# A change to a kernel

A Trainium2 kernel in Tile for eight cores. Each change is traced through the code before it is run; then its result is given, and at the end why.

## The inputs

From the reference program:

~~~python
D_MODEL = 1024
BATCH = 1
SEQ = 512
DEPTH = 2
GRID_W = 64
CTX_LEN = 256
N_MOD = 9
EPS = 1e-6
D_FF = int(round(8 * D_MODEL / 3 / 256)) * 256
HEAD_DIM = 64
GROUP_WIDTH = D_MODEL // 4
MIX_WIDTH = 4 * GROUP_WIDTH
RET_HEADS = GROUP_WIDTH // HEAD_DIM
RET_QK_DIM = HEAD_DIM
RET_V_DIM = HEAD_DIM
RET_CHUNK = 128
RET_THETA = 10000.0
FNET_GROUPS = GROUP_WIDTH // HEAD_DIM
FNET_GROUP_DIM = HEAD_DIM
ATT_Q_HEADS = GROUP_WIDTH // HEAD_DIM
ATT_KV_HEADS = ATT_Q_HEADS // 2
ATT_GROUP = ATT_Q_HEADS // ATT_KV_HEADS
ATT_QBLOCK = 128
ROPE_THETA = 10000.0
GM_GROUPS = GROUP_WIDTH // HEAD_DIM
GM_GROUP_DIM = HEAD_DIM
GM_CHUNK = 128
PROJ_WIDTHS = (RET_HEADS * RET_QK_DIM, RET_HEADS * RET_QK_DIM, RET_HEADS * RET_V_DIM, RET_HEADS * RET_V_DIM,
               FNET_GROUPS * FNET_GROUP_DIM,
               ATT_Q_HEADS * HEAD_DIM, ATT_KV_HEADS * HEAD_DIM, ATT_KV_HEADS * HEAD_DIM,
               GM_GROUPS * GM_GROUP_DIM, GM_GROUPS * GM_GROUP_DIM)
~~~

The reference program's inputs, by name, type and shape, before any split over the cores:

~~~text
x: bfloat16 [1, 512, 1024]
c: bfloat16 [1, 1024]
ctx: bfloat16 [1, 256, 1024]
c_ctx: bfloat16 [1024]
ada_w: bfloat16 [2, 1024, 9216]
ada_b: bfloat16 [2, 9216]
norm_ffn1: bfloat16 [2, 1024]
ffn1_w_gu: bfloat16 [2, 1024, 5632]
ffn1_w_down: bfloat16 [2, 2816, 1024]
norm_mix: bfloat16 [2, 1024]
w_in: bfloat16 [2, 1024, 2304]
ret_log_decay_fwd: bfloat16 [2, 4]
ret_log_decay_bwd: bfloat16 [2, 4]
ret_norm: bfloat16 [2, 256]
att_q_norm: bfloat16 [2, 64]
att_k_norm: bfloat16 [2, 64]
gmlp_norm: bfloat16 [2, 256]
gmlp_w_s: bfloat16 [2, 4, 128, 128]
gmlp_b_s: bfloat16 [2, 4, 128]
w_out: bfloat16 [2, 1024, 1024]
norm_ffn2: bfloat16 [2, 1024]
ffn2_w_gu: bfloat16 [2, 1024, 5632]
ffn2_w_down: bfloat16 [2, 2816, 1024]
final_norm: bfloat16 [1024]
~~~

## The kernel

This version passes the check below. Parts that the changes do not touch are left out, as marked.

~~~python
from collections import deque
import numpy as np
import ml_dtypes
import concourse.bass as bass
import concourse.tile as tile
from concourse import mybir
from concourse.masks import make_identity
F32 = mybir.dt.float32
BF = mybir.dt.bfloat16
ALU = mybir.AluOpType
AF = mybir.ActivationFunctionType
AX = mybir.AxisListType
# ... lines 13 to 38 left out
def _tables():
# ... lines 40 to 56 left out
    kk = np.stack([kc, ks], 1)
    qc = np.concatenate([rc * f(0.125), ac], -1).reshape(6, 128, 128).transpose(1, 0, 2)
    qs = np.concatenate([rs * f(0.125), as_], -1).reshape(6, 128, 128).transpose(1, 0, 2)
    qq = np.stack([np.stack([t[:, [s, 2 + 2 * s, 3 + 2 * s]] for t in (qc, qs)], 1) for s in range(2)])
# ... lines 61 to 65 left out
    for s in range(2):
        sl = slice(256 * s, 256 * s + 256)
        t = np.concatenate([np.cos(ang[:, sl]), np.sin(ang[:, sl])], 1)
        dl.append(t.reshape(4, 128, 512).transpose(1, 0, 2))
        sl = slice(128 * s, 128 * s + 128)
        t = np.concatenate([np.cos(angc[:, sl]), np.sin(angc[:, sl])], 1)
        dc.append(t.reshape(2, 128, 256).transpose(1, 0, 2))
    d = np.arange(64, dtype=np.float64)
    angd = 2 * np.pi * np.outer(d, d) / 64
    cd = np.stack([np.cos(angd) / np.sqrt(512 * 64.0), -np.sin(angd) / np.sqrt(512 * 64.0),
                   np.cos(angd) / np.sqrt(256 * 64.0), -np.sin(angd) / np.sqrt(256 * 64.0)], 1)
    bf = ml_dtypes.bfloat16
    return dict(
        kk=np.ascontiguousarray(kk.reshape(128, 1536), f),
        qq=np.ascontiguousarray(qq.reshape(2, 128, 768), f),
# ... lines 81 to 83 left out
        so=np.stack([np.zeros((128, 1), f), np.full((128, 1), 256, f)]),
    )
def kernel(tc: tile.TileContext, ins: dict, outs: list) -> None:
    from contextlib import ExitStack
    with ExitStack() as es:
        _build(tc, ins, outs, es)
def _build(tc, ins, outs, es):
    nc = tc.nc
    V, S, P, T, Y = nc.vector, nc.scalar, nc.gpsimd, nc.tensor, nc.sync
    tabs = {k: nc.inline_tensor(v, name="tab_" + k) for k, v in _tables().items()}
    cst = es.enter_context(tc.sbuf_pool(name="cst", bufs=1))
    wts = es.enter_context(tc.sbuf_pool(name="wts", bufs=1))
    wk = es.enter_context(tc.sbuf_pool(name="wk", bufs=2))
    psp = es.enter_context(tc.psum_pool(name="psp", bufs=1))
    def bank(tag="mm", bufs=5, dt=F32, n=512):
        return psp.tile([128, n], dt, name="ps_" + tag, tag=tag, bufs=bufs)
    def small(dt=F32, n=512):
        return bank("sm", 3, dt, n)
    pid = Y.partition_id()
    hd = pid // 2
    sd = pid % 2
    pid_v = V.partition_id()
    sd_v = pid_v % 2
    sd_t = T.partition_id() % 2
    xt = wk.tile([128, 4, 128], BF, name="xt", tag="xt", bufs=1)
# ... lines 109 to 114 stand in the diff
    so = cst.tile([128, 1], F32, name="so")
    S.dma_start(out=rowsA[2:10, :], in_=ins["c"][0].rearrange("(k p) -> k p", p=128))
    S.dma_start(out=rowsA[10:18, :], in_=ins["c_ctx"].rearrange("(k p) -> k p", p=128))
    S.dma_start(out=rowsA[0:2, :], in_=ins["norm_ffn1"][:, :])
    S.dma_start(out=ct[:], in_=ins["ctx"][0].rearrange("(t p) d -> p t d", p=128))
    for j, nm in enumerate(("ret_log_decay_fwd", "ret_log_decay_bwd")):
        S.dma_start(out=lgb[:, 2 * j : 2 * j + 2], in_=ins[nm].rearrange("l a -> a l").broadcast_to([128, 2]))
    S.dma_start(out=xt[:], in_=ins["x"][0].rearrange("(t p) d -> p t d", p=128))
    loads = deque()
    loaded = set()
    issued = []
    def pace(dma, after):
        if after is not None:
            tc.add_manual_dep(dma.ins, after.ins.name, mybir.DependencyInfo(mybir.DependencyClass.Sync, mybir.DependencyReason.DATA), reason="paced load")
    def pump(after=None):
        key, us, fn = loads.popleft()
        dma = fn()
        if after is not None:
            pace(dma, after)
        if us >= 0.1:
            ahead = us
            for prev, cost in reversed(issued):
                ahead += cost
                if ahead > WINDOW[0] and len(issued) > 5:
                    pace(dma, prev)
                    break
            issued.append((dma, us))
        if all(k != key for k, _, _ in loads):
            loaded.add(key)
    def need(*keys):
        for key in keys:
            while key not in loaded:
                pump()
    def mm(out, lhsT, rhs, start, stop):
        T.matmul(out, lhsT=lhsT, rhs=rhs, start=start, stop=stop)
    def later(key, us, out, in_):
        loads.append((key, us, lambda: Y.dma_start(out=out, in_=in_)))
    ada = {}
    def ada_own(i):
        ada[i] = wk.tile([128, 8, 128], BF, name=f"ada_{i}", tag=f"recL{i}", bufs=1)
        src = ins["ada_w"][0].rearrange("(k p) f -> p k f", p=128)
        later(f"ada_{i}", 1.4, ada[i][:], src[:, :, bass.ds(pid * 128 + 1024 * i, 128)])
    wgu, wdn = {}, {}
    def load_ffn(l, w):
        gu = ins[f"ffn{w}_w_gu"][l].rearrange("(k p) f -> p k f", p=128)
        dn = ins[f"ffn{w}_w_down"][l]
        key = f"gu{l}{w}"
        def tile_first(ab, k0, cell):
            def go():
                if (l, w) not in wgu:
                    wgu[l, w] = wts.tile([128, 2, 8, FC], BF, name=f"wgu{l}{w}", tag="wgu", bufs=2)
                return Y.dma_start(out=wgu[l, w][:, ab, k0 : k0 + 4], in_=gu[:, k0 : k0 + 4, bass.ds(pid * FC + D_FF * ab, FC)])
            return go
        for ab in range(2):
            for k0 in (0, 4):
                loads.append((key, 1.1, tile_first(ab, k0, None)))
        def dn_a():
            wdn[l, w] = wts.tile([128, 3, 1024], BF, name=f"wdn{l}{w}", tag="wdn", bufs=2)
            return Y.dma_start(out=wdn[l, w][:, 0:2, :], in_=dn[0:256].rearrange("(k p) f -> p k f", p=128))
        loads.append((f"dn{l}{w}", 1.6, dn_a))
        loads.append((f"dn{l}{w}", 0.6, lambda: Y.dma_start(out=wdn[l, w][0:96, 2, :], in_=dn[256:352])))
    adaf = {0: [None] * 3, 1: [None] * 3}
    def load_ada(l):
        src = ins["ada_w"][l].rearrange("(k p) f -> p k f", p=128)
        def piece(j, k0):
            def go():
                if l == 0 and j == 2:
                    t = wk.tile([128, 4, 384], BF, name=f"adaf{l}{j}", tag="smrl" if k0 else "pTl", bufs=1)
                else:
                    t = wts.tile([128, 4, 384], BF, name=f"adaf{l}{j}", tag="adaf", bufs=4)
                if k0 == 0:
                    adaf[l][j] = []
                adaf[l][j].append(t)
                return Y.dma_start(out=t[:], in_=src[:, k0 : k0 + 4, bass.ds(pid * 1152 + 384 * j, 384)])
            return go
        for j in range(3):
            for k0 in (0, 4):
                loads.append((f"adaf{l}{j}", 1.2, piece(j, k0)))
    win_k, win_q, wout = {}, {}, {}
    def load_win(l):
        wi = ins["w_in"][l].rearrange("(k p) f -> p k f", p=128)
        kv = pid // 4
# ... lines 197 to 199 left out
        for key, d, tag, n, off in ((f"wink{l}", win_k, "wink", 320, offs), (f"winq{l}", win_q, "winq", 512, offq)):
            def go(j, o, d=d, tag=tag, n=n):
                def f():
                    if j == 0:
                        d[l] = wts.tile([128, 8, n], BF, name=f"{tag}{l}", tag=tag)
                    return Y.dma_start(out=d[l][:, :, 64 * j : 64 * j + 64], in_=wi[:, :, bass.ds(o, 64)])
                return f
            for j, o in enumerate(off):
                loads.append((key, 0.73, go(j, o)))
    def load_wout(l):
        w = wts.tile([128, 4, 2, 128], BF, name=f"wout{l}", tag=f"wout{l}")
        src = ins["w_out"][l].rearrange("(g h p) d -> g p h d", g=4, p=64)
        for j, (top, bot) in enumerate(((0, 3), (1, 2))):
            later(f"wout{l}", 0.37, w[0:64, :, j, :], src[top])
            later(f"wout{l}", 0.37, w[64:128, :, j, :], src[bot])
        wout[l] = w
    def load_rows():
        for l in range(2):
            later("rowsB", 0.05, rowsB[9 * l : 9 * l + 9, :], ins["ada_b"][l : l + 1, bass.ds(pid * 1152, 1152)].rearrange("a (j p) -> (a j) p", p=128))
        later("rowsB", 0.05, rowsB[18:20, :], ins["norm_mix"][:, :])
# ... lines 220 to 236 stand in the diff
    V.tensor_copy(out=idb[:], in_=idf[:])
    ones = cst.tile([128, 1], BF, name="ones")
# ... lines 239 to 251 stand in the diff
            inc = cc.remote_dma_broadcast_einops(dst, src, remote_sem=cc.sems[0], repeat=pat)
            cc.wait_inc(cc.sems[0], inc, acquire=[dst])
    def alltoall(dst, src, stream):
        with tc.collective(replica_groups=GROUPS, shared_outs=[dst], sems=1, stream=stream) as cc:
            inc = cc.remote_dma_broadcast_einops(dst, src, remote_sem=cc.sems[0], rearrange="R p S f -> S p R f")
            cc.wait_inc(cc.sems[0], inc, acquire=[dst])
    rp = small(BF, 1024)
    T.transpose(rp[:, 0:32], rowsA[:], idb[0:32, 0:32])
# ... lines 260 to 270 stand in the diff
        G1[l] = cst.tile([128, 3, 2], F32, name=f"g1{l}")
        gate[l] = cst.tile([128, 3, 2], F32, name=f"gate{l}")
        shb[l] = cst.tile([128, 3, 8, 2], BF, name=f"shb{l}")
    g1first = cst.tile([128, 2], F32, name="g1first")
    shfirst = cst.tile([128, 8, 2], BF, name="shfirst")
    def ada_first(i):
        if f"ada_{i}" not in loaded:
            pump()
        ps = small()
        for k in range(8):
# ... lines 281 to 291 stand in the diff
        for j in range(9):
            need(f"adaf{l}{j // 3}")
            for k in range(8):
                mm(ps[:, 2 * j : 2 * j + 2], lhsT=adaf[l][j // 3][k // 4][:, k % 4, 128 * (j % 3) : 128 * (j % 3) + 128], rhs=cs[:, :, k], start=(k == 0), stop=(k == 7))
            if j % 3 == 2 and j < 8:
                yield
        am = wk.tile([128, 9, 2], F32, name="am", tag="am", bufs=1)
        V.tensor_tensor(
            out=am[:], in0=ps[:, 0:18].rearrange("p (a b) -> p a b", b=2),
            in1=rTB[:, 9 * l : 9 * l + 9].unsqueeze(2).broadcast_to([128, 9, 2]), op=ALU.add,
        )
        ag = wk.tile([128, 8, 18], F32, name="ag", tag="ag", bufs=1)
        gather(ag[:], am[:].rearrange("p a b -> p (a b)"), "A")
        yield
        gv = ag[:].rearrange("p r (j c) -> p (r j) c", c=2)
        V.tensor_copy(out=mod[l][:].unsqueeze(2), in_=gv.rearrange("p (i k) c -> p i k c", k=8)[:, :, bass.ds(pid_v, 1), :])
        V.tensor_copy(out=shb[l][:], in_=gv.rearrange("p (w g) c -> p w g c", w=3)[:, :, 0:8, :])
        for w, col in ((0, None), (1, 18), (2, 20)):
            nrm = rTA[:, l : l + 1] if w == 0 else rTB[:, col + l : col + l + 1]
            V.tensor_scalar(out=G1[l][:, w, :], in0=mod[l][:, 3 * w + 1, :], scalar1=1.0, scalar2=nrm, op0=ALU.add, op1=ALU.mult)
            V.tensor_scalar(out=gate[l][:, w, :], in0=mod[l][:, 3 * w + 2, :], scalar1=(1.0 if w == 1 else 0.5), scalar2=None, op0=ALU.mult)
    cond = {"C": 1, "L0": 0, "L1": 0}
    h = {c: cst.tile([128, 256], F32, name="h" + c) for c in ("C", "L0", "L1")}
    def load_h(c, src):
        tp = small(BF, 1024)
        for j in range(2):
            T.transpose(tp[:, j * 128 : j * 128 + 128], src[:, j, :], idb[:])
        V.tensor_copy(out=h[c][:], in_=tp[:, 0:256])
# ... lines 320 to 322 left out
    NGF = {"C": ngf[:, 0], "L0": ngf[:, 1], "L1": ngf[:, 2]}
    NG = {"C": ngb[:, 0], "L0": ngb[:, 1], "L1": ngb[:, 2]}
    rtok = cst.tile([128, 3, 2], F32, name="rtok")
    CI = {"C": 0, "L0": 1, "L1": 2}
    sqs, nns = {}, {}
    def pay_a(c, g1):
        n = wk.tile([128, NW], F32, name="nn", tag="nn" + c, bufs=1)
        sq = wk.tile([128, 256], BF, name="sq", tag="sq")
        S.activation(out=sq[:], in_=h[c][:], func=AF.Square)
        last = V.tensor_scalar(out=n[:].bitcast(BF)[:, 0:256], in0=h[c][:], scalar1=g1, scalar2=None, op0=ALU.mult)
        sqs[c], nns[c] = sq, n
        return last
    def sumsq(c, dst):
        ps = small()
        for j in range(2):
            mm(ps[:, j : j + 1], lhsT=sqs[c][:, j * 128 : j * 128 + 128], rhs=ones[:], start=True, stop=True)
        V.tensor_copy(out=dst, in_=ps[:, 0:2])
# ... lines 340 to 346 left out
        V.tensor_reduce(out=tot[:], in_=NGF[c][:, :, 128:130].rearrange("p r j -> p j r"), axis=AX.X, op=ALU.add)
        rstd(tot[:], 2, 1.0 / 1024, dst)
    def rms(c):
        rms_total(c, rtok[:, CI[c], :])
    biasf = {}
    def bias_ffn(l, w, sh):
        need(f"gu{l}{w}")
        ps = small()
        b = cst.tile([128, 3, 2, 2], F32, name=f"bias{l}{w}", tag="biasf", bufs=2)
        for m in range(3):
            sz = FSZ[m]
            for ab in range(2):
                o = 4 * m + 2 * ab
                for k in range(8):
                    mm(ps[0:sz, o : o + 2], lhsT=wgu[l, w][:, ab, k, 128 * m : 128 * m + sz], rhs=sh[:, k, :], start=(k == 0), stop=(k == 7))
        V.tensor_copy(out=b[:, 0:2].rearrange("p a b c -> p (a b c)"), in_=ps[:, 0:8])
        V.tensor_copy(out=b[0:96, 2].rearrange("p b c -> p (b c)"), in_=ps[0:96, 8:12])
        biasf[l, w] = b
    bmk = cst.tile([128, 2, 320], F32, name="bmk")
    bmq = cst.tile([128, 2, 512], F32, name="bmq")
    def bias_mix(l):
        for cn in range(2):
# ... lines 369 to 442 left out
        ps = small()
        for r in range(8):
            mm(ps[:, 0:256], lhsT=idb[:], rhs=recs[c][:, r, :], start=(r == 0), stop=(r == 7))
        V.scalar_tensor_tensor(out=h[c][:], in0=ps[:, 0:256], scalar=gate[l][:, wi, cond[c] : cond[c] + 1], in1=h[c][:], op0=ALU.mult, op1=ALU.add)
# ... lines 447 to 449 left out
    kk = cst.tile([128, 2, 6, 128], F32, name="kk")
    qq = cst.tile([128, 2, 3, 128], F32, name="qq")
# ... lines 452 to 454 left out
    gn = cst.tile([128, 4, 2, 64], BF, name="gn")
# ... lines 456 to 470 left out
        V.tensor_copy(out=rTB[:], in_=tp[:, 0:32])
    LW = 640
    gmask = {}
    def decay_masks():
        scratch = wk.tile([128, 3, LW], F32, name="it", tag="mgl", bufs=1)
        it = scratch[:, 2].bitcast(mybir.dt.int32)
        P.iota(it, pattern=[[1, LW]], base=-384, channel_multiplier=-1)
        V.tensor_copy(out=lgf[:, 0:4], in_=lgb[:])
        V.tensor_scalar(out=lgf[:, 4:6], in0=lgb[:, 2:4], scalar1=-1.0, scalar2=None, op0=ALU.mult)
        sh = wk.tile([128, 4], F32, name="sh", tag="sh", bufs=1)
        V.tensor_copy(out=sh[:, 0:1], in_=so[:])
        V.tensor_scalar(out=sh[:, 1:2], in0=so[:], scalar1=0.5, scalar2=None, op0=ALU.mult)
        V.tensor_scalar(out=sh[:, 2:3], in0=so[:], scalar1=256.0, scalar2=None, op0=ALU.add)
        V.tensor_scalar(out=sh[:, 3:4], in0=so[:], scalar1=-1.0, scalar2=512.0, op0=ALU.mult, op1=ALU.add)
        V.tensor_scalar(out=lgf[:, 6:8], in0=lgf[:, 0:2], scalar1=sh[:, 2:3], scalar2=None, op0=ALU.mult)
        V.tensor_scalar(out=lgf[:, 8:10], in0=lgf[:, 2:4], scalar1=sh[:, 3:4], scalar2=None, op0=ALU.mult)
# ... lines 487 to 490 left out
        def both(src, n, off, dsts):
            pn = scratch
            eq = wk.tile([128, LW], BF, name="deq", tag="deq", bufs=1)
            V.tensor_scalar(out=pn[:, 0, 0:n], in0=src, scalar1=off, scalar2=0.0, op0=ALU.add, op1=ALU.max)
            V.tensor_scalar(out=pn[:, 1, 0:n], in0=src, scalar1=off, scalar2=0.0, op0=ALU.add, op1=ALU.min)
            aa = []
            for l, dst in dsts:
                a = wk.tile([128, LW], F32, name="dma", tag="on", bufs=1) if l == 0 else wk.tile([128, LW], F32, name="dmz", tag="qa", bufs=1)
                S.mul(out=a[:, 0:n], in_=pn[:, 0, 0:n], mul=lgf[:, l : l + 1])
                aa.append(a)
            V.tensor_scalar(out=eq[:, 0:n], in0=src, scalar1=off, scalar2=0.0, op0=ALU.add, op1=ALU.is_equal)
            for (l, dst), a in zip(dsts, aa):
                V.scalar_tensor_tensor(out=a[:, 0:n], in0=pn[:, 1, 0:n], scalar=lgf[:, 4 + l : 5 + l], in1=a[:, 0:n], op0=ALU.mult, op1=ALU.add)
                S.activation(out=dst, in_=a[:, 0:n], func=AF.Exp)
            for (l, dst), a in zip(dsts, aa):
                V.tensor_tensor(out=dst, in0=dst, in1=eq[:, 0:n], op=ALU.add)
        both(it, LW, sh[:, 0:1], [(l, gmask["l", l][:]) for l in range(2)])
        yield
        both(it[:, 256:512], 256, sh[:, 1:2], [(0, gmask["c", 0][:])])
        for l in range(2):
            b = wk.tile([128, 2, 384], F32, name="dmb", tag="on", bufs=1)
            S.activation(out=b[:, 0], in_=it[:, 256:640], func=AF.Exp, scale=lgf[:, l : l + 1], bias=lgf[:, 6 + l : 7 + l])
            S.activation(out=b[:, 1], in_=it[:, 256:640], func=AF.Exp, scale=lgf[:, 4 + l : 5 + l], bias=lgf[:, 8 + l : 9 + l])
            V.tensor_tensor(out=gmask["x", l][:], in0=b[:, 0], in1=b[:, 1], op=ALU.add)
        yield
    def spatial_T():
        need("wsr")
        for ll in range(2):
            tp = small(BF, 1024)
            T.transpose(tp[:, 0:128], wsr[:, ll, :], idb[:])
            V.tensor_copy(out=wsT[:, ll, :], in_=tp[:, 0:128])
    kg = cst.tile([128, 2, 6, 64], F32, name="kg")
    qg = cst.tile([128, 2, 3, 64], F32, name="qg")
    def gains(l):
        need("gn", "kk", "qq")
        for out, tab, a, n in ((kg, kk, 1, 6), (qg, qq, 0, 3)):
            g = gn[:, a, l, :]
            P.tensor_tensor(out=out[:, 0], in0=tab[:, 0, :, 64:128], in1=g.unsqueeze(1).broadcast_to([128, n, 64]), op=ALU.mult)
            for u in range(2):
                P.tensor_tensor(
# ... lines 531 to 549 stand in the diff
        for t in range(nt):
            V.scalar_tensor_tensor(out=lo[:, t], in0=src[:, t], scalar=r[:, t : t + 1], in1=hi[:, t], op0=ALU.mult, op1=ALU.subtract)
    def touch(func):
        S.activation(out=junk1[:], in_=mhalf[:, 0:1], func=func)
    junk1 = cst.tile([128, 1], F32, name="junk1")
    def att_rms(srcs):
        q = wk.tile([128, 2], F32, name="arq", tag="arq")
# ... lines 557 to 568 stand in the diff
        ncol = 256 if (l == 1 and ci == 0) else 320
        ps = []
        for t in range(2):
            ps.append(bank())
            for k in range(8):
                mm(ps[t][:, 0:ncol], lhsT=ng[:, k, 128 * t : 128 * t + 128], rhs=win_k[l][:, k, 0:ncol], start=(k == 0), stop=(k == 7))
            yield
# ... lines 576 to 589 stand in the diff
        for t in range(2):
            T.transpose(tp[:, 128 * t : 128 * t + 128], kb[:, t, 0:128], idb[:])
            T.transpose(tp[0:64, 256 + 128 * t : 384 + 128 * t], kb[:, t, 128:192], idb[:])
        S.copy(out=KA[ci][:], in_=tp[:, 0:256])
        V.tensor_copy(out=KR[ci][:], in_=tp[0:64, 256:512])
    mixed = {}
    def mix_own(l, lat):
        need("qq", "dft", f"winq{l}")
        nt = 2 if lat else 1
        nq = 128 * nt
        cn = 0 if lat else 1
        tag = "l" if lat else "c"
        own = wk.tile([128, 2], F32, name="own", tag="own")
        if lat:
            V.tensor_copy(out=own[:].unsqueeze(1), in_=rtok[:, bass.ds(sd_v + 1, 1), :])
        else:
            V.tensor_copy(out=own[:, 0:1], in_=rtok[:, 0, bass.ds(sd_v, 1)])
        qf = wk.tile([128, nt, 512], F32, name="qf", tag="on" if lat else "onc", bufs=1)
        sg = wk.tile([128, 2, 64], F32, name="sg", tag="sg")
        gu = wk.tile([128, nt, 320], F32, name="gu", tag="qa" if lat else "qac", bufs=1)
        pq = []
        yield 0
        for t in range(nt):
            pq.append(bank())
            for k in range(8):
                if lat:
                    lhsT = ngb[:, bass.ds(sd_t + 1, 1), k, 128 * t : 128 * t + 128].rearrange("p a t -> p (a t)")
                else:
                    lhsT = ngb[:, 0, k, bass.ds(sd_t * 128, 128)]
                mm(pq[t][:], lhsT=lhsT, rhs=win_q[l][:, k, :], start=(k == 0), stop=(k == 7))
# ... lines 620 to 629 stand in the diff
                split(at, r, qb[:, :, 0:64], qb[:, :, 192:256], nt)
# ... lines 631 to 637 stand in the diff
            for t in range(nt):
# ... lines 639 to 644 stand in the diff
        gmv = wk.tile([128, 2, 2], F32, name="gmv", tag="gmv")
        for t in range(nt):
            V.bn_stats(out=gst[:, t, :], in_=gu[:, t, 64:320])
# ... lines 648 to 658 stand in the diff
        pe_ = wk.tile([128, nt, 768 if lat else 256], BF, name="pe", tag="pe" + tag, bufs=1)
        dg = wk.tile([128, 2, 128], BF, name="dg", tag="dg")
        for t in range(nt):
            groups = [(0, [0])] + ([(256, [1, 2])] if lat else [])
            sc, mx = [], wk.tile([128, 4], F32, name="mx", tag="mx")
            for gi, (off, cis) in enumerate(groups):
                ps = bank()
                for j, ci in enumerate(cis):
                    o = ps[:, 256 * j : 256 * j + 256]
                    mm(o, lhsT=qT[:, 0, 128 * t : 128 * t + 128], rhs=KA[ci][:], start=True, stop=False)
                    mm(o, lhsT=qT[64:128, 1, 128 * t : 128 * t + 128], rhs=KA[ci][64:128, :], start=False, stop=True)
                V.tensor_reduce(out=mx[:, gi : gi + 1], in_=ps[:, 0 : 256 * len(cis)], axis=AX.X, op=ALU.max)
                sc.append((off, 256 * len(cis), ps))
            if lat:
                V.tensor_scalar(out=mx[:, 2:3], in0=mx[:, 0:1], scalar1=mx[:, 1:2], scalar2=-0.125, op0=ALU.max, op1=ALU.mult)
            else:
                V.tensor_scalar(out=mx[:, 2:3], in0=mx[:, 0:1], scalar1=-0.125, scalar2=None, op0=ALU.mult)
            sm = wk.tile([128, 4], F32, name="smx", tag="smx")
            for gi, (off, n, ps) in enumerate(sc):
                S.activation(out=pe_[:, t, off : off + n], in_=ps[:, 0:n], func=AF.Exp, scale=0.125, bias=mx[:, 2:3], accum_out=sm[:, gi : gi + 1])
            sc_sm = sm
            mixed["sm", t] = sc_sm
        cis = [1, 2] if lat else [0]
        tab = dftl if lat else dftc
        ps = bank()
        for j, ci in enumerate(cis):
            for t in range(2):
# ... lines 686 to 693 stand in the diff
            for t in range(2):
                if ci == 0:
                    m = gmask["x" if lat else "c", l][:, 128 - 128 * t : 128 - 128 * t + nq]
                else:
# ... lines 698 to 712 stand in the diff
        for t in range(nt):
            for i, (ci, kt) in enumerate(keys):
                mm(ps[:, 64 * t : 64 * t + 64], lhsT=sm_r[:, i, 128 * t : 128 * t + 128], rhs=VT[ci][:, kt, 0:64], start=(i == 0), stop=(i == nk - 1))
        rst = wk.tile([128, 2, 6], F32, name="rst", tag="rst")
        rmv = wk.tile([128, 2, 2], F32, name="rmv", tag="rmv")
        for t in range(nt):
            V.bn_stats(out=rst[:, t, :], in_=ps[:, 64 * t : 64 * t + 64])
        for t in range(nt):
            V.bn_aggr(out=rmv[:, t, :], in_=rst[:, t, :])
        rr = rstd(rmv[:, 0:nt, 1], nt, 1.0)
        pT = wk.tile([128, 6 if lat else 2, nq], BF, name="pT", tag="pT" + tag, bufs=1)
        for i0 in range(0, nk, 2):
            pp = bank()
            for i in range(2):
                for t in range(nt):
                    mm(pp[:, nq * i + 128 * t : nq * i + 128 * t + 128], lhsT=pe_[:, t, 128 * (i0 + i) : 128 * (i0 + i) + 128], rhs=dg[:, t, :], start=True, stop=True)
            src = pp[:, 0 : 2 * nq].rearrange("p (a b) -> p a b", a=2)
            if i0 == 2:
                V.tensor_copy(out=pT[:, i0 : i0 + 2, 0:nq], in_=src)
            else:
                S.copy(out=pT[:, i0 : i0 + 2, 0:nq], in_=src)
        ro = wk.tile([128, 2, 64], F32, name="ro", tag="ro")
        for t in range(nt):
            V.tensor_scalar(out=ro[:, t, :], in0=ps[:, 64 * t : 64 * t + 64], scalar1=rmv[:, t, 0:1], scalar2=rr[:, t : t + 1], op0=ALU.subtract, op1=ALU.mult)
        V.tensor_tensor(out=oa[:, 0:nt, 0:64], in0=ro[:, 0:nt], in1=sg[:, 0:nt], op=ALU.mult)
        pay_ = wk.tile([128, 2, nq], BF, name="pay" + tag, tag="pay" + tag, bufs=1)
        ps = bank()
        cdo = 0 if lat else 2
        mm(ps[0:64, 0:nq], lhsT=cd[:, cdo, :], rhs=fa[:, 0:nq], start=True, stop=False)
        mm(ps[0:64, 0:nq], lhsT=cd[:, cdo + 1, :], rhs=fa[:, nq : 2 * nq], start=False, stop=True)
        yield 1
        for i, (ci, kt) in enumerate(keys):
            mm(ps[64:128, 0:nq], lhsT=VT[ci][:, kt, 64:128], rhs=pT[:, i, 0:nq], start=(i == 0), stop=(i == nk - 1))
        S.copy(out=pay_[:, 1, :], in_=ps[:, 0:nq])
        tp = small(BF, 1024)
        for t in range(nt):
            T.transpose(tp[:, 128 * t : 128 * t + 128], oa[:, t, :], idb[:])
        V.tensor_copy(out=pay_[:, 0, :], in_=tp[:, 0:nq])
        all_ = wk.tile([128, 8, 2 * nq], BF, name="mg" + tag, tag="mgl" if lat else "recC", bufs=1)
        gather(all_[:], pay_[:].rearrange("p a b -> p (a b)"), "M" + tag)
        mixed[tag] = all_
    def mix_out(l, c):
        all_ = mixed["c" if c == "C" else "l"]
        need(f"wout{l}")
        ps = bank()
        nq, halves = (128, (0, 1)) if c == "C" else (256, (CI[c] - 1,))
# ... lines 759 to 764 left out
        V.scalar_tensor_tensor(out=h[c][:], in0=ps[:, 0:256], scalar=gate[l][:, 1, cond[c] : cond[c] + 1], in1=h[c][:], op0=ALU.mult, op1=ALU.add)
    def run(g):
        for _ in g:
            pass
    class Fill:
        def __init__(self, *gens):
            self.gens = deque(gens)
        def step(self, n=1):
            while n > 0 and self.gens:
                got = next(self.gens[0], self)
                if got is self:
                    self.gens.popleft()
                else:
                    n -= 1
        def step1(self):
            if next(self.gens[0], self) is self:
                self.gens.popleft()
        def all(self):
            while self.gens:
                self.step()
    def weave(g, fill):
        for n in g:
            fill.step(1 if n is None else n)
    def one(f, *a):
        f(*a)
        yield
# ... lines 791 to 807 stand in the diff
        load_ffn(0, 2)
        load_wout(0)
        load_ada(1)
        load_ffn(1, 1)
        load_win(1)
        load_wout(1)
        load_ffn(1, 2)
        mk = decay_masks()
        next(mk)
        rms("C")
        need("adaf02")
        u = Fill(up("C", 0, 1, lambda: bias_ffn(0, 1, shfirst[:])))
        u.step(3)
        rms("L0")
        u.all()
        need("winq0")
        u = Fill(up("L0", 0, 1))
        u.step(3)
        rms("L1")
        rows_b()
        u.all()
        run(down("C", 0, 1))
        touch(AF.Exp)
# ... lines 831 to 837 stand in the diff
        u = Fill(up("L1", 0, 1))
        u.step(2)
        a0.step(2)
        need("dn02")
        u.step(2)
        a0.all()
# ... lines 844 to 849 stand in the diff
        d.step(2)
        pay_b("C")
        d.all()
        need("adaf11")
        bm = Fill(bias_mix(0))
        bm.step(1)
        fin("L0", 0, 1)
        pay_a("L0", g1_of("L0", 0, 1))
        bm.step(1)
        pay_b("L0")
        bm.step(1)
        rms("C")
        fin("L1", 0, 1)
        pay_a("L1", g1_of("L1", 0, 1))
        bm.all()
# ... lines 865 to 909 stand in the diff
        f = Fill(up("C", 0, 2), down("C", 0, 2))
        f.step(3)
        for c in ("L0", "L1"):
            mix_out(0, c)
            pay_a(c, g1_of(c, 0, 2))
            f.step(1)
            pay_b(c)
        f.step(1)
        rms("L0")
        f.all()
        bias_ffn(1, 1, shb[1][:, 0])
        u = Fill(up("L0", 0, 2))
        u.step(3)
        rms("L1")
        u.all()
        u = Fill(up("L1", 0, 2))
        u.step(1)
        fin("C", 0, 2)
        pay_a("C", g1_of("C", 1, 0))
        u.step(2)
        pay_b("C")
        u.all()
        need("dn11", "wout1")
        run(down("L0", 0, 2))
        rms("C")
        f = Fill(up("C", 1, 1), down("C", 1, 1))
        run(down("L1", 0, 2))
        need("dn12")
        f.step(3)
        fin("L0", 0, 2)
        pay_a("L0", g1_of("L0", 1, 0))
        f.step(1)
        pay_b("L0")
        f.step(1)
        fin("L1", 0, 2)
        pay_a("L1", g1_of("L1", 1, 0))
        f.step(1)
        pay_b("L1")
        f.step(2)
        rms("L0")
        f.all()
        u = Fill(up("L0", 1, 1))
        u.step(4)
        rms("L1")
        u.all()
        u = Fill(up("L1", 1, 1))
        u.step(1)
        fin("C", 1, 1)
        pay_a("C", g1_of("C", 1, 1))
        u.step(2)
        pay_b("C")
        u.all()
        run(down("L0", 1, 1))
        run(down("L1", 1, 1))
        rms("C")
        bm = Fill(bias_mix(1))
        bm.step(1)
        fin("L0", 1, 1)
        pay_a("L0", g1_of("L0", 1, 1))
        bm.step(1)
        pay_b("L0")
        bm.all()
        fin("L1", 1, 1)
        pay_a("L1", g1_of("L1", 1, 1))
        k = Fill(kv_a("C", 1))
        k.step(1)
        pay_b("L1")
        k.all()
        rms("L0")
        bias_ffn(1, 2, shb[1][:, 2])
        k0 = Fill(kv_a("L0", 1))
        k0.step(2)
# ... lines 982 to 996 stand in the diff
            mix_out(1, c)
            pay_a(c, g1_of(c, 1, 2))
            pay_b(c)
        rms("L0")
        u = Fill(up("L0", 1, 2))
        u.step(3)
        rms("L1")
        u.all()
        run(up("L1", 1, 2))
        run(down("L0", 1, 2))
        run(down("L1", 1, 2))
        for i, c in enumerate(("L0", "L1")):
# ... lines 1009 to 1012 left out
            V.tensor_scalar(out=n[:], in0=h[c][:], scalar1=rTB[:, 22:23], scalar2=None, op0=ALU.mult)
            tp = small()
            for t in range(2):
                T.transpose(tp[:, 128 * t : 128 * t + 128], n[:, 128 * t : 128 * t + 128], idf[:])
# ... lines 1017 to 1020 left out
        for i, c in enumerate(("L0", "L1")):
# ... lines 1022 to 1024 left out
            for t in range(2):
                fo = wk.tile([128, 8, 128], BF, name="fout", tag="ft")
                src = og[:, :, 128 * t : 128 * t + 128]
                if t == 0:
                    V.tensor_scalar(out=fo[:], in0=src, scalar1=rf[:, 0:1], scalar2=None, op0=ALU.mult)
                else:
                    S.mul(out=fo[:], in_=src, mul=rf[:, 1:2])
# ... lines 1032 to 1035 left out
~~~

## The check

Each version is built for the chip and then run in the instruction-level simulator with its race detector on. The run must end, and the outputs must be finite and agree with the reference within bounds. A version can fail by a data race, a semaphore race, a deadlock, NaN or inf, wrong values, a read of memory that it has not written, or a refusal by the build. The simulator fills memory that was never written with NaN and refuses most reads of bytes that still belong to an earlier tile. Tile gives a tile its slot at its first write; tiles of one tag take their slots in the order in which the code first writes them, while other ready work may be reordered; a deadlock over slots is found when the kernel is built.

## Change 1, to the kernel above

~~~diff
--- before.py
+++ after.py
@@ -109,6 +109,7 @@
     ct = wk.tile([128, 2, 128], BF, name="ct", tag="ct", bufs=1)
     rowsA = cst.tile([32, 128], BF, name="rowsA")
     rowsB = cst.tile([32, 128], BF, name="rowsB")
+    rowsC = cst.tile([2, 128], BF, name="rowsC")
     V.memset(rowsA[:], 0.0)
     V.memset(rowsB[:], 0.0)
     lgb = cst.tile([128, 4], BF, name="lgb")
@@ -220,17 +221,17 @@
         later("rowsB", 0.05, rowsB[20:22, :], ins["norm_ffn2"][:, :])
         later("rowsB", 0.05, rowsB[22:23, :], ins["final_norm"].rearrange("(a p) -> a p", a=1))
         later("rowsB", 0.05, rowsB[23:25, :], ins["gmlp_b_s"].rearrange("l a p -> (l a) p"))
-    later("ada_b", 0.05, rowsA[18:20, :], ins["ada_b"][0].rearrange("(i c) -> i c", c=1024)[0:2, bass.ds(pid * 128, 128)])
+    later("ada_b", 0.05, rowsC[:], ins["ada_b"][0].rearrange("(i c) -> i c", c=1024)[0:2, bass.ds(pid * 128, 128)])
     ada_own(1)
+    load_ffn(0, 1)
+    for _ in range(4):
+        pump()
+    tail = [loads.pop() for _ in range(2)]
+    ada_own(0)
     later("so", 0.06, so[:], tabs["so"][bass.ds(sd, 1)].rearrange("a p f -> (a p) f"))
-    load_ffn(0, 1)
-    tail = [loads.pop() for _ in range(4)]
-    ada_own(0)
     loads.extend(reversed(tail))
     load_rows()
     load_ada(0)
-    for _ in range(6):
-        pump()
     idf = cst.tile([128, 128], F32, name="idf")
     make_identity(nc, idf[:])
     idb = cst.tile([128, 128], BF, name="idb")
@@ -239,13 +240,14 @@
     V.memset(ones[:], 1.0)
     mhalf = cst.tile([128, 8], F32, name="mhalf")
     V.memset(mhalf[:], -0.5)
+    pows = []
     def rstd(x, n, scale, out=None):
         m = wk.tile([128, 8], F32, name="rs_m", tag="rs_m", bufs=4)
         if out is None:
             r = wk.tile([128, 8], F32, name="rs_r", tag="rs_r", bufs=6)
             out = r[:, 0:n]
         V.tensor_scalar(out=m[:, 0:n], in0=x, scalar1=scale, scalar2=EPS, op0=ALU.mult, op1=ALU.add)
-        P.tensor_tensor(out=out, in0=m[:, 0:n], in1=mhalf[:, 0:n], op=ALU.pow)
+        pows.append(P.tensor_tensor(out=out, in0=m[:, 0:n], in1=mhalf[:, 0:n], op=ALU.pow))
         return out
     def gather(dst, src, stream, pat="R p f -> S p R f"):
         with tc.collective(replica_groups=GROUPS, shared_outs=[dst], sems=1, stream=stream) as cc:
@@ -260,11 +262,15 @@
     rTA = cst.tile([128, 32], F32, name="rTA")
     V.tensor_copy(out=rTA[:], in_=rp[:, 0:32])
     rTB = cst.tile([128, 32], F32, name="rTB")
+    rTC = cst.tile([128, 2], F32, name="rTC")
     cs = cst.tile([128, 2, 8], BF, name="cs")
     th = wk.tile([128, 16], F32, name="cth", tag="cth", bufs=1)
     S.activation(out=th[:], in_=rTA[:, 2:18], func=AF.Tanh, scale=0.5)
     V.tensor_scalar(out=th[:], in0=th[:], scalar1=1.0, scalar2=0.5, op0=ALU.add, op1=ALU.mult)
     V.tensor_tensor(out=cs[:].rearrange("p a b -> p (a b)"), in0=th[:], in1=rTA[:, 2:18], op=ALU.mult)
+    rq = small(BF, 1024)
+    T.transpose(rq[:, 0:2], rowsC[:], idb[0:2, 0:2])
+    V.tensor_copy(out=rTC[:], in_=rq[:, 0:2])
     mod, G1, gate, shb = {}, {}, {}, {}
     for l in range(2):
         mod[l] = cst.tile([128, 9, 2], F32, name=f"mod{l}")
@@ -281,11 +287,11 @@
             mm(ps[:, 0:2], lhsT=ada[i][:, k, :], rhs=cs[:, :, k], start=(k == 0), stop=(k == 7))
         if i == 1:
             m1 = wk.tile([128, 2], F32, name="m1", tag="m1")
-            V.tensor_scalar(out=m1[:], in0=ps[:, 0:2], scalar1=rTA[:, 19:20], scalar2=1.0, op0=ALU.add, op1=ALU.add)
+            V.tensor_scalar(out=m1[:], in0=ps[:, 0:2], scalar1=rTC[:, 1:2], scalar2=1.0, op0=ALU.add, op1=ALU.add)
             V.tensor_scalar(out=g1first[:], in0=m1[:], scalar1=rTA[:, 0:1], scalar2=None, op0=ALU.mult)
         else:
             m0 = wk.tile([128, 2], BF, name="m0", tag="m0")
-            V.tensor_scalar(out=m0[:], in0=ps[:, 0:2], scalar1=rTA[:, 18:19], scalar2=None, op0=ALU.add)
+            V.tensor_scalar(out=m0[:], in0=ps[:, 0:2], scalar1=rTC[:, 0:1], scalar2=None, op0=ALU.add)
             gather(shfirst[:], m0[:], "A")
     def do_ada(l):
         ps = small()
@@ -531,19 +537,23 @@
                     out=out[:, 1, :, 32 * u : 32 * u + 32], in0=tab[:, 1, :, 64 + 32 * u : 96 + 32 * u],
                     in1=g[:, 32 - 32 * u : 64 - 32 * u].unsqueeze(1).broadcast_to([128, n, 32]), op=ALU.mult,
                 )
-    def rope(src, tab, gtab, nt, out_r):
+    def rope(src, tab, gtab, nt, out_r, hook):
         t1 = wk.tile([128, 2, 128], F32, name="rp1", tag="rp1")
         t2 = wk.tile([128, 2, 128], F32, name="rp2", tag="rp2")
         for eng, o, cos, sin in ((V, 64, gtab[0], gtab[1]), (P, 0, tab[0][:, :, 0:64], tab[1][:, :, 0:64])):
-            eng.tensor_tensor(out=t1[:, 0:nt, o : o + 64], in0=src[:, :, o : o + 64], in1=cos, op=ALU.mult)
+            first = eng.tensor_tensor(out=t1[:, 0:nt, o : o + 64], in0=src[:, :, o : o + 64], in1=cos, op=ALU.mult)
+            if not o:
+                pace(first, pows[-1])
             for u in range(2):
                 d, e = 32 * u, 32 - 32 * u
                 eng.tensor_tensor(out=t2[:, 0:nt, o + d : o + d + 32], in0=src[:, :, o + e : o + e + 32], in1=sin[:, :, d : d + 32], op=ALU.mult)
+                if o and u == 0:
+                    r = hook()
             if o:
                 V.tensor_tensor(out=t1[:, 0:nt, 64:128], in0=t1[:, 0:nt, 64:128], in1=t2[:, 0:nt, 64:128], op=ALU.add)
             else:
                 P.tensor_tensor(out=out_r, in0=t1[:, 0:nt, 0:64], in1=t2[:, 0:nt, 0:64], op=ALU.add)
-        return t1[:, 0:nt, 64:128]
+        return t1[:, 0:nt, 64:128], r
     def split(src, r, hi, lo, nt):
         for t in range(nt):
             V.tensor_scalar(out=hi[:, t], in0=src[:, t], scalar1=r[:, t : t + 1], scalar2=None, op0=ALU.mult)
@@ -557,12 +567,12 @@
         for t, src in enumerate(srcs):
             junk = wk.tile([128, 64], BF, name="ar", tag="ar")
             S.activation(out=junk[:], in_=src, func=AF.Square, accum_out=q[:, t : t + 1])
-        return rstd(q[:, 0 : len(srcs)], len(srcs), 1.0 / 64)
+        return lambda: rstd(q[:, 0 : len(srcs)], len(srcs), 1.0 / 64)
     VT = [cst.tile([128, 2, 192], BF, name=f"VT{i}") for i in range(3)]
     KA = [cst.tile([128, 256], BF, name=f"KA{i}") for i in range(3)]
     KR = [cst.tile([64, 256], BF, name=f"KR{i}") for i in range(3)]
     kbs = {}
-    def kv_a(c, l):
+    def kv_a(c, l, late=False):
         need("gn", "kk", f"wink{l}")
         ci, ng = CI[c], NG[c]
         kf = wk.tile([128, 2, 128], F32, name="kf", tag="kf")
@@ -576,14 +586,20 @@
         cn = cond[c]
         for t in range(2):
             V.scalar_tensor_tensor(out=kf[:, t], in0=ps[t][:, 0:128], scalar=rtok[:, ci, t : t + 1], in1=bmk[:, cn, 0:128], op0=ALU.mult, op1=ALU.add)
-        r = att_rms([kf[:, t, 64:128] for t in range(2)])
+        hook = att_rms([kf[:, t, 64:128] for t in range(2)])
         kb = wk.tile([128, 2, 192], BF, name="kb", tag="kb")
+        kbs[c] = kb
         sl = slice(2 * ci, 2 * ci + 2)
-        at = rope(kf[:], [kk[:, a, sl, :] for a in range(2)], [kg[:, a, sl, :] for a in range(2)], 2, kb[:, :, 128:192])
+        at, r = rope(kf[:], [kk[:, a, sl, :] for a in range(2)], [kg[:, a, sl, :] for a in range(2)], 2, kb[:, :, 128:192], hook)
+        def values():
+            for t in range(2):
+                V.scalar_tensor_tensor(out=VT[ci][:, t, 0 : ncol - 128], in0=ps[t][:, 128:ncol], scalar=rtok[:, ci, t : t + 1], in1=bmk[:, cn, 128:ncol], op0=ALU.mult, op1=ALU.add)
+        if not late:
+            values()
         split(at, r, kb[:, :, 64:128], kb[:, :, 0:64], 2)
-        for t in range(2):
-            V.scalar_tensor_tensor(out=VT[ci][:, t, 0 : ncol - 128], in0=ps[t][:, 128:ncol], scalar=rtok[:, ci, t : t + 1], in1=bmk[:, cn, 128:ncol], op0=ALU.mult, op1=ALU.add)
-        kbs[c] = kb
+        if late:
+            yield
+            values()
     def kv_b(c):
         ci, kb = CI[c], kbs[c]
         tp = small(BF, 1024)
@@ -620,10 +636,10 @@
             yield 0
         for t in range(nt):
             V.scalar_tensor_tensor(out=qf[:, t, 0:128], in0=pq[t][:, 0:128], scalar=own[:, t : t + 1], in1=bmq[:, cn, 0:128], op0=ALU.mult, op1=ALU.add)
-        r = att_rms([qf[:, t, 64:128] for t in range(nt)])
+        hook = att_rms([qf[:, t, 64:128] for t in range(nt)])
         qb = wk.tile([128, nt, 256], BF, name="qb", tag="qb" + tag, bufs=1)
         sl = slice(1, 3) if lat else slice(0, 1)
-        at = rope(qf[:, :, 0:128], [qq[:, a, sl, :] for a in range(2)], [qg[:, a, sl, :] for a in range(2)], nt, qb[:, :, 128:192])
+        at, r = rope(qf[:, :, 0:128], [qq[:, a, sl, :] for a in range(2)], [qg[:, a, sl, :] for a in range(2)], nt, qb[:, :, 128:192], hook)
         for t in range(nt):
             V.scalar_tensor_tensor(out=qf[:, t, 128:512], in0=pq[t][:, 128:512], scalar=own[:, t : t + 1], in1=bmq[:, cn, 128:512], op0=ALU.mult, op1=ALU.add)
             if t == 0:
@@ -631,7 +647,6 @@
         S.copy(out=qb[:, :, 64:128], in_=qb[:, :, 0:64])
         S.activation(out=sg[:, 0:nt], in_=qf[:, 0:nt, 128:192], func=AF.Tanh, scale=0.5)
         S.activation(out=gu[:, 0:nt], in_=qf[:, 0:nt, 192:512], func=AF.Gelu_apprx_tanh)
-        touch(AF.Exp)
         yield 4
         tp = small(BF, 1024)
         for a in range(2):
@@ -639,6 +654,7 @@
                 T.transpose(tp[:, nq * a + 128 * t : nq * a + 128 * t + 128], qb[:, t, 128 * a : 128 * a + 128], idb[:])
         qT = wk.tile([128, 2, nq], BF, name="qT", tag="qT" + tag, bufs=1)
         V.tensor_copy(out=qT[:, :, 0:nq], in_=tp[:, 0 : 2 * nq].rearrange("p (a b) -> p a b", a=2))
+        yield 0
         V.scalar_tensor_tensor(out=sg[:, 0:nt], in0=sg[:, 0:nt], scalar=1.0, in1=qf[:, 0:nt, 128:192], op0=ALU.add, op1=ALU.mult)
         V.scalar_tensor_tensor(out=sg[:, 0:nt], in0=sg[:, 0:nt], scalar=0.5, in1=gn[:, 2, l, :].unsqueeze(1).broadcast_to([128, nt, 64]), op0=ALU.mult, op1=ALU.mult)
         gst = wk.tile([128, 2, 6], F32, name="gst", tag="gst")
@@ -648,11 +664,6 @@
         for t in range(nt):
             V.bn_aggr(out=gmv[:, t, :], in_=gst[:, t, :])
         gr = rstd(gmv[:, 0:nt, 1], nt, 1.0)
-        vn = wk.tile([128, 2, 64], F32, name="vn", tag="vn")
-        vb = wk.tile([128, 2, 64], BF, name="vb", tag="vb")
-        for t in range(nt):
-            V.tensor_scalar(out=vn[:, t, :], in0=gu[:, t, 64:128], scalar1=gmv[:, t, 0:1], scalar2=gr[:, t : t + 1], op0=ALU.subtract, op1=ALU.mult)
-        V.tensor_tensor(out=vb[:, 0:nt], in0=vn[:, 0:nt], in1=gn[:, 3, l, :].unsqueeze(1).broadcast_to([128, nt, 64]), op=ALU.mult)
         yield 1
         keys = [(0, 0), (0, 1)] + ([(1, 0), (1, 1), (2, 0), (2, 1)] if lat else [])
         nk = len(keys)
@@ -686,8 +697,17 @@
                 mm(ps[0:64, 0 : 2 * nq], lhsT=VT[ci][:, t, 128:192], rhs=tab[:, 2 * j + t, :], start=(j == 0 and t == 0), stop=(j == len(cis) - 1 and t == 1))
         fa = wk.tile([64, 2 * nq], BF, name="fa", tag="fa" + tag, bufs=1)
         S.copy(out=fa[:, 0 : 2 * nq], in_=ps[0:64, 0 : 2 * nq])
+        def normalizers():
+            for t in range(nt):
+                sm = mixed["sm", t]
+                if lat:
+                    V.tensor_tensor(out=sm[:, 0:1], in0=sm[:, 0:1], in1=sm[:, 1:2], op=ALU.add)
+                V.reciprocal(out=sm[:, 2:3], in_=sm[:, 0:1])
+                V.tensor_scalar(out=dg[:, t, :], in0=idb[:], scalar1=sm[:, 2:3], scalar2=None, op0=ALU.mult)
         sm_r = wk.tile([128, 6 if lat else 2, nq], BF, name="smr", tag="smr" + tag, bufs=1)
         for ci in range(nk // 2):
+            if ci == 1:
+                normalizers()
             ps = bank()
             for t in range(2):
                 mm(ps[:, nq * t : nq * t + nq], lhsT=KR[ci][:, 128 * t : 128 * t + 128], rhs=qT[0:64, 1, 0:nq], start=True, stop=True)
@@ -698,15 +718,16 @@
                     kt = 2 * (ci - 1) + t
                     m = gmask["l", l][:, 384 - 128 * kt : 384 - 128 * kt + nq]
                 V.tensor_tensor(out=sm_r[:, 2 * ci + t, 0:nq], in0=ps[:, nq * t : nq * t + nq], in1=m, op=ALU.mult)
+        if not lat:
+            normalizers()
+        vn = wk.tile([128, 2, 64], F32, name="vn", tag="vn")
+        vb = wk.tile([128, 2, 64], BF, name="vb", tag="vb")
+        for t in range(nt):
+            V.tensor_scalar(out=vn[:, t, :], in0=gu[:, t, 64:128], scalar1=gmv[:, t, 0:1], scalar2=gr[:, t : t + 1], op0=ALU.subtract, op1=ALU.mult)
+        V.tensor_tensor(out=vb[:, 0:nt], in0=vn[:, 0:nt], in1=gn[:, 3, l, :].unsqueeze(1).broadcast_to([128, nt, 64]), op=ALU.mult)
         oa = wk.tile([128, 2, 128], BF, name="oa", tag="oa")
         ps = small()
         mm(ps[:, 0 : 64 * nt], lhsT=wsT[:, l, :], rhs=vb[:, 0:nt].rearrange("p a b -> p (a b)"), start=True, stop=True)
-        for t in range(nt):
-            sm = mixed["sm", t]
-            if lat:
-                V.tensor_tensor(out=sm[:, 0:1], in0=sm[:, 0:1], in1=sm[:, 1:2], op=ALU.add)
-            V.reciprocal(out=sm[:, 2:3], in_=sm[:, 0:1])
-            V.tensor_scalar(out=dg[:, t, :], in0=idb[:], scalar1=sm[:, 2:3], scalar2=None, op0=ALU.mult)
         V.scalar_tensor_tensor(out=oa[:, 0:nt, 64:128], in0=ps[:, 0 : 64 * nt].rearrange("p (a b) -> p a b", b=64), scalar=rTB[:, 23 + l : 24 + l], in1=gu[:, 0:nt, 0:64], op0=ALU.add, op1=ALU.mult)
         yield 2
         ps = small()
@@ -791,17 +812,19 @@
     def order():
         load_h("C", ct[:])
         ada_first(1)
-        pump(pay_a("C", g1first[:, 1:2]))
+        pc = pay_a("C", g1first[:, 1:2])
         pay_b("C")
-        pump()
+        pump(pc)
+        pump(pc)
         load_h("L0", xt[:, 0:2])
         load_h("L1", xt[:, 2:4])
         pay_a("L0", g1first[:, 0:1])
         pay_a("L1", g1first[:, 0:1])
+        pump(pc)
         ada_first(0)
         pay_b("L0")
         pay_b("L1")
-        need("gu01")
+        need("gu01", "so")
         load_win(0)
         mixer_loads_a()
         mixer_loads_b()
@@ -831,7 +854,6 @@
         need("dft")
         run(mk)
         touch(AF.Silu)
-        gains(0)
         a0 = Fill(do_ada(0))
         a0.step(1)
         WINDOW[0] = 3.0
@@ -844,6 +866,7 @@
         u.all()
         need("wout0")
         run(down("L0", 0, 1))
+        gains(0)
         fin("C", 0, 1)
         pay_a("C", g1_of("C", 0, 1))
         d = Fill(down("L1", 0, 1))
@@ -865,45 +888,52 @@
         pay_b("L1")
         spatial_T()
         run(kv_a("C", 0))
-        oc = Fill(mix_own(0, False))
+        rms("L0")
+        oc = mix_own(0, False)
+        next(oc, None)
+        next(oc, None)
+        k0 = Fill(kv_a("L0", 0))
+        k0.step(2)
         touch(AF.Gelu_apprx_tanh)
-        oc.step1()
-        oc.step1()
+        next(oc, None)
+        kv_b("C")
+        touch(AF.Exp)
+        rms("L1")
+        k0.all()
+        k1 = Fill(kv_a("L1", 0, True))
+        k1.step(2)
+        next(oc, None)
+        kv_b("L0")
+        k1.step(1)
+        need("gu11")
+        ol = mix_own(0, True)
+        next(ol)
+        next(ol)
+        kv_b("L1")
+        next(ol)
+        next(oc, None)
+        next(oc, None)
+        touch(AF.Gelu_apprx_tanh)
+        next(ol)
+        touch(AF.Exp)
+        k1.all()
         a1 = do_ada(1)
         next(a1)
-        rms("L0")
-        oc.step1()
-        kv_b("C")
-        k0 = Fill(kv_a("L0", 0))
-        k0.step(2)
-        rms("L1")
-        k0.all()
-        oc.step1()
-        run(kv_a("L1", 0))
-        need("gu11")
-        oc.step1()
-        ol = mix_own(0, True)
-        next(ol)
-        next(ol)
-        kv_b("L0")
-        next(ol)
-        touch(AF.Gelu_apprx_tanh)
-        next(ol)
-        oc.step1()
-        kv_b("L1")
-        next(ol)
-        oc.all()
-        gains(1)
+        bias_ffn(0, 2, shb[0][:, 2])
+        next(ol)
+        next(oc, None)
         next(a1)
         next(ol)
+        next(ol)
+        next(oc, None)
         need("wink1", "winq1")
         next(a1)
-        bias_ffn(0, 2, shb[0][:, 2])
+        gains(1)
+        next(ol)
         mix_out(0, "C")
         pay_a("C", g1_of("C", 0, 2))
-        next(ol)
+        run(ol)
         pay_b("C")
-        run(ol)
         touch(AF.Silu)
         run(a1)
         rms("C")
@@ -982,15 +1012,18 @@
         rms("L1")
         k0.all()
         kv_b("C")
+        k1 = Fill(kv_a("L1", 1, True))
+        k1.step(3)
         ol = mix_own(1, True)
-        run(kv_a("L1", 1))
         next(ol)
         next(ol)
         kv_b("L0")
         next(ol)
+        kv_b("L1")
         touch(AF.Gelu_apprx_tanh)
         next(ol)
-        kv_b("L1")
+        touch(AF.Exp)
+        k1.all()
         run(ol)
         touch(AF.Silu)
         for c in ("L0", "L1"):
~~~

### Trace

1. Hunks in order.
- rowsC [2,128] BF is added.
- The `ada_b` DMA goes to `rowsC`, and the four early pumps now come before `ada_own(0)`.
- `rstd` records its pow in `pows`.
- rTC is made by a new transpose into `rq` (tag sm).
- `ada_first` reads rTC.
- `rope` takes a hook and paces its first GpSimd multiply.
- `att_rms` returns a lambda.
- `kv_a` gains `late`, which holds two mm banks over a yield.
- `mix_own` gains a yield, loses a touch, and moves vn/vb and the normalizers.
- `order()` reorders layer 0, and layer 1 uses a late L1.

2. Load queue by hand. It starts ada_b, ada_1, gu01 (four), dn a, dn b. Four pumps issue ada_b, ada_1, gu(0,0), gu(0,4). `tail` pops dn b and dn a; ada_0 and so follow the two remaining gu pieces; `reversed(tail)` restores dn a, dn b. Then come rowsB and adaf0. In `order()` the three `pump(pc)` issue gu(1,0), gu(1,4), ada_0. Thus `ada_first(1)` and `ada_first(0)` both find their key loaded. `need("gu01", "so")` then pumps so.

3. Is `so` written before it is read? The printed readers stand in `decay_masks`, first entered by `next(mk)`, after that need. Some lines around 456 to 470 are left out; no printed reader is earlier.

4. rowsC: the DMA writes both rows of 128 columns, so no memset is missing. `T.transpose(rq[:, 0:2], rowsC[:], idb[0:2, 0:2])` reads 2 partitions and writes [128,2]. The PSUM page says a 2-byte transpose writes pairs as whole words; a count of 2 from offset 0 is one aligned word. idb is filled before. `rTC[:, 1:2]` is row 1, the scale chunk that rowsA row 19 held; `rTC[:, 0:1]` is row 0. Both are F32 per-partition scalars.

5. Does `pump(pc)` get an instruction? `pay_a` returns the V.tensor_scalar result, used before in the same way. pc does not depend on the paced DMAs: it needs g1first, hence ada_1 and rTC, both issued by the first pumps. No circle.

6. `rope`: the V pass comes first (o=64), so `r = hook()` runs at u=0, before `return ..., r`. The hook calls `rstd`, whose pow becomes `pows[-1]`. In the P pass o=0, so `pace(first, pows[-1])` makes the multiply wait on that pow. The pow needs q (ScalarE squares of kf or qf) and m (VectorE), neither of which needs the P multiply. The wait points backwards. Both printed callers unpack two values.

7. `r` reaches `split` written: the hook has issued the pow, and split reads r as a tracked tile. rs_r has six slots; arq has two, and each q is read within its own call.

8. Yields of `mix_own`. For oc (nt=1): own, t0, 4, 0, 1, 2, 1, end. The `next(oc, None)` calls number 2, then 1, 1, 2, 1, 1: eight, so the last reaches the gather that sets `mixed["c"]`, before `mix_out(0, "C")`. For ol (nt=2) there are eight yields; the calls are 2, 1, 1, 1, 2, 1, then `run(ol)`. No bare next runs off the end.

9. Do oc and ol clobber `mixed["sm", t]`? The write and `normalizers()` lie in one segment, between `yield 1` and `yield 2`, so no other generator steps between. For lat, nk // 2 = 3, so `if ci == 1` fires once; for C, `if not lat` fires. dg is written before the segment after `yield 2` reads it. smx has two slots, and ol makes two, after oc has read its one.

10. Late values: k1 yields t0, t1, then late. `k1.step(2)` and `k1.step(1)` stop after split, so `kv_b("L1")` finds kb written and `kbs[c]` set. `k1.all()` writes VT[2] after the fourth ol step; the first ol read of VT[2] is in the seventh. In layer 1, `step(3)` stops at the same place and `k1.all()` precedes `run(ol)`. bmk is rebuilt only by `bias_mix(1)`, after layer 0's values.

11. Banks under tag mm, five. At k1's stop two are held. ol's pq0 and pq1 make four. oc's sixth step then has one: score (read by the max and the exp), fa (read by `S.copy`), then the retention bank (read by V.tensor_tensor). Each ends before the next is needed, and none waits on pq or k1. After ol's fourth step and `k1.all()` four come free. oc's seventh step holds one over its yield; ol's attention needs two score banks at a time beside it. No cycle.

12. Tag sm, three: a1 holds one across its yields. Beside it `bias_ffn`, ol's tp, oc's retention output, ol's gate and oc's tp each free theirs within their segment. Two slots suffice.

13. kb and kf have two slots: L1's kb reuses C's, and `kv_b("C")` precedes k1's first kb write in both layers. sg, gst, gmv, vn, vb, oa and dg carry at most oc and ol.

14. Tag adaf, four slots. adaf0 uses four, adaf10 and adaf11 the next four. `need("gu11")` now issues adaf12 before `next(a1)`, although adaf12 needs adaf10's slots, released by a1's matmuls j=0..2. Could this lock? adaf12's DMA waits for those matmuls. They need adaf10 (issued by `need("adaf11")`), cs and one sm bank. The earlier users of sm need wsT, kb and the like, whose loads all stand ahead of adaf12 in the queue. The matmuls need nothing behind adaf12 in the queue, and the wait ends.

15. wink1 and winq1 are requested after all printed reads of wink0 and winq0. gains(0) precedes `kv_a("C", 0)`. gains(1) follows k1's rope and ol's fourth step, so kg and qg are overwritten after their last layer-0 reads.

16. `rms("L0")` and `rms("L1")` come after their `pay_b` and before `k0` or `k1` use rtok. `bias_ffn(0, 2, shb[0])` follows `a0.all()`. The order of collectives is the same program on all cores.

17. Growth of SBUF is two tiny constants; the total cannot be formed from the printed lines.

18. Weighing: no read precedes its write, no generator is miscounted, and no slot waits on itself. The riskiest places are the adaf12 slot, closed by a1's matmuls needing nothing behind it, and VT[2], closed by `k1.all()` before ol's attention. The forecast is a pass, with a residue for the slot order of step 14.

Verdict before the run: it passes the check (chance of passing: 84 in 100).

### Result

The version passed the check.

## Why change 1 passed

A near version read memory that it had not written, or went out of bounds:

~~~text
concourse.bass_interp.WorkerFailure: Worker process crashed during simulation: 1 (exit code 1), 2 (exit code 1), 3 (exit code 1), 4 (exit code 1), 5 (exit code 1), 6 (exit code 1), 7 (exit code 1), 8 (exit code 1)
Worker 1 raised RuntimeError: Attempt to read data for sbuf tensor so_120 (id: 12) accessed memory that's uninitialized
(The other workers' errors are in this exception's `raised`, and on stderr.)
~~~

From that version to this one:

~~~diff
--- before.py
+++ after.py
@@ -825,5 +825,5 @@
         pay_b("L0")
         pay_b("L1")
-        need("gu01")
+        need("gu01", "so")
         load_win(0)
         mixer_loads_a()
~~~

The place most easily broken was the early load of `so`. `later(...)` only queues; the write is recorded when `pump` runs. The old queue put `so` third, within the six early pumps. Now the four early pumps issue ada_b, ada_1 and two gu pieces, `so` is queued behind ada_0, and the three `pump(pc)` issue the last two gu pieces and ada_0. `so` is then at the head, unissued, while all of gu01 has been issued.

In the near version `need("gu01")` therefore finds its key loaded and pumps nothing. `next(mk)` then reaches `V.tensor_copy(out=sh[:, 0:1], in_=so[:])`; the printed call that would pump the queue next, `need("adaf02")`, stands after it. The message names `so_120` as uninitialized. It does not name the reader, so this copy is the likely one. Tile orders a read after writes already recorded; a DMA issued later in the code cannot supply it. In this version `need("gu01", "so")` pumps the head of the queue before `next(mk)`. The rule comes from the code of `need` and `pump`, and the message confirms it. A chip was not run.

The trace in hindsight. The forecast was right. Steps 2 and 3 decided it: the recounted queue matches, and `need("gu01", "so")` does issue `so` before `next(mk)`. Step 18, though, ranked the adaf12 slot and VT[2] as riskiest, not this load. Step 7's "each q is read within its own call" is false of `att_rms`: it now returns a lambda, and q is read when `rope` calls the hook, still in the same generator segment. The generator counts (eight calls each), the late VT[2] write and the five-bank count recount correctly. The pass settles step 14's doubt over adaf12's slots for the build and simulator. Step 3 rested partly on left-out lines for other readers of `so`, and step 13's and 17's space and slot views were not tested on a chip.

To carry over. When a change reorders a queue of deferred loads or its pump counts, recount which entry each pump issues, and check that every tile read next has its queued load issued by a pump or a `need` traced before that read, since a `need` of a key already loaded pumps nothing.
